# A change to a kernel

A Trainium2 kernel in raw Bass. Each change is traced through the code before it is run; then its result is given, and at the end why.

## The inputs

From the reference program:

~~~python
D_MODEL = 1024
BATCH = 1
SEQ = 256
DEPTH = 2
N_HEADS = 16
HEAD_DIM = D_MODEL // N_HEADS
N_KV_GROUPS = 4
HEADS_PER_GROUP = N_HEADS // N_KV_GROUPS
N_BRANCH = 3
CMP_LEN = 32
CMP_STRIDE = 16
CMP_HIDDEN = 4 * HEAD_DIM
SLC_LEN = 64
SLC_TOP_N = 16
WINDOW = 512
Q_BLOCK = 64
D_FF = 2816
CONV_WIDTH = 3
RMS_EPS = 1e-6
NEG_INF = -1e30
FORCE_SCORE = 1e30
GRID_W = 64
CTX_LEN = 256
N_MIXERS = 3
Q_BLOCK_2 = 128
ROPE_BASE = 10000.0
NORM_EPS = 1e-6
DIFF_DH = 64
DIFF_HEADS = D_MODEL // (2 * DIFF_DH)
GQA_DH = 128
GQA_HEADS = D_MODEL // GQA_DH
GQA_KV_HEADS = max(GQA_HEADS // 4, 1)
GQA_GROUP = GQA_HEADS // GQA_KV_HEADS
GLA_HEADS = 4
GLA_DK = D_MODEL // 2
GLA_DV = D_MODEL
GLA_DK_H = GLA_DK // GLA_HEADS
GLA_DV_H = GLA_DV // GLA_HEADS
GLA_GATE_RANK = 16
GLA_TAU = 16.0
GLA_CHUNK = 64
FFN_HIDDEN = ((8 * D_MODEL // 3 + 255) // 256) * 256
N_A = len(range(0, DEPTH, N_MIXERS))
N_B = len(range(1, DEPTH, N_MIXERS))
N_C = len(range(2, DEPTH, N_MIXERS))
def setup_inputs(seed=0):
    out = dict(first_inputs(seed))
    for name, value in second_inputs(seed + 1).items():
        if name != "x":
            out[name + "_2"] = value
    return out
def setup_inputs(seed=0):
    import zlib
    import numpy as np
    out = dict(_drawn_inputs(seed))
    spreads = {}
    factors = {'ada_b': 2.814,
     'kv_norm_g': 3.07,
     'kv_ada_b': 8.0,
     'cmp_pos': 3.199,
     'ada_b_2': 5.0,
     'norm1_g_2': 8.0,
     'norm2_g_2': 8.0,
     'diff_q_norm_2': 8.0,
     'diff_k_norm_2': 8.0,
     'diff_lambda_q1_2': 64.0,
     'diff_lambda_k1_2': 64.0,
     'diff_lambda_q2_2': 8.0,
     'diff_lambda_k2_2': 8.0,
     'diff_subln_2': 8.0,
     'gqa_q_norm_2': 8.0,
     'gqa_k_norm_2': 8.0}
    for name, (base, spread) in spreads.items():
        noise = np.random.default_rng([zlib.crc32(name.encode()), seed]).standard_normal(out[name].shape)
        drawn = base * np.exp(spread * noise) if base else spread * noise
        out[name] = jnp.asarray(drawn.astype(out[name].dtype))
    for name, factor in factors.items():
        out[name] = (out[name] * factor).astype(out[name].dtype)
    return out
~~~

## The kernel

This version passes the check below. Parts that the changes do not touch are left out, as marked.

~~~python
from contextlib import ExitStack, contextmanager
import concourse.bass as bass
import numpy as np
from concourse import mybir
F32 = mybir.dt.float32
F32R = mybir.dt.float32r
ALU = mybir.AluOpType
ACT = mybir.ActivationFunctionType
AX_X = mybir.AxisListType.X
P = 128
D = 1024
KC = D // P
# ... lines 13 to 15 left out
UNIT = 2048
WCOL = UNIT // KC
RING = 3
# ... lines 19 to 41 left out
    def done(self, ins, sem, label=None, by=1):
        ins.then_inc(sem, by)
        self.now[sem.name] = self.now.get(sem.name, 0) + by
        if label is not None:
            assert label not in self.marks, label
            self.marks[label] = self.now[sem.name]
    def at(self, label):
        return 1 if self.known is None else self.known[label]
def trace(nc, t, io, out, stop):
    ctx = ExitStack()
    with ctx:
# ... lines 53 to 57 left out
        w_hi = sb("w_hi", [P, RING, UNIT], F32R)
        w_lo = sb("w_lo", [P, RING, UNIT], F32R)
        ada = sb("ada", [P, ADA_RING, UNIT])
        xs = sb("xs", [P, 4, D])
        h_hi = sb("h_hi", [P, KC * 512], F32R)
        h_lo = sb("h_lo", [P, KC * 512], F32R)
        mid = sb("mid", [P, FC * 512])
# ... lines 65 to 70 left out
        modv = sb("modv", [P, 32, 16])
        modc = sb("modc", [P, 3, 16])
# ... lines 73 to 107 left out
        pe_s = sem("pe_s")
        dve_s = sem("dve_s")
        act_s = sem("act_s")
        pool_s = sem("pool_s")
# ... lines 112 to 155 left out
        def mv(s, j):
            return VECS.index(s["v0"] + j)
        def bias_col(p):
            v = VECS[p]
            if v < 9:
                return col_at["ada_b"] + v * KC
            if v < 11:
                return col_at["kv_ada_b"] + (v - 9) * KC
            if v < 20:
                return col_at["ada_b"] + (v - 2) * KC
            return col_at["ada_b_2"] + (v - 20) * KC
# ... lines 167 to 175 left out
        def norm_col(layer, sub, which):
            return col_at["norm_g"] + ((layer * 3 + sub) * 2 + which) * KC
        plan = [("prologue",)]
        N = dict(unit=0, vec=2, chunk=0, bstep=0, silu=0, step=[0, 0, 0])
        def add(kind, w_in, w_out, T, nvec, v0, g_pre, g_post, weight, steps, parts, bsteps, Td=None):
            hb, slots = (2048, 0) if len(subs) in (4, 5, 6) else (0, 0 if (Td or T) == 512 else 2048)
            s = dict(n=len(subs), kind=kind, Td=Td or T, hb=hb, slots=slots, A=1 if len(subs) == 4 else 0, xb=0 if T == 256 and len(subs) not in (3, 4) else 4, cs=(1, 0) if kind == "diff" else (0, 1),
                     ks=[3, 4, 5, 6, 7, 0, 1, 2] if kind == "diff" else list(range(KC)), w_in=w_in, w_out=w_out, T=T, v=N["vec"], nvec=nvec, v0=v0, dv=len(subs) in (0, 1, 2, 4, 6, 8), u=N["unit"], c=N["chunk"],
                     b=N["bstep"], sc=N["silu"], sb=list(N["step"]), g_pre=g_pre, g_post=g_post, weight=weight,
# ... lines 185 to 194 left out
        subs = []
        half, one = 0.5, 1.0
        add("ffn", io["ffn_w_in"][0, 0], io["ffn_w_out"][0, 0], 256, 5, 0, norm_col(0, 0, 0), norm_col(0, 0, 1), half, 11, 2, 11)
        add("conv", io["a_w_in"][0], io["a_w_out"][0], 256, 2, 3, norm_col(0, 1, 0), norm_col(0, 1, 1), one, 4, 3, 4)
        add("ffn", io["ffn_w_in"][0, 1], io["ffn_w_out"][0, 1], 256, 5, 6, norm_col(0, 2, 0), norm_col(0, 2, 1), half, 11, 2, 11)
        add("kv", io["kv_w"], None, 256, 0, 9, col_at["kv_norm_g"], None, one, 6, 1, 0)
        add("ffn", io["ffn_w_in"][1, 0], io["ffn_w_out"][1, 0], 256, 5, 11, norm_col(1, 0, 0), norm_col(1, 0, 1), half, 11, 2, 11)
        add("nsa", io["b_w_in"][0], io["b_w_out"][0], 256, 6, 14, norm_col(1, 1, 0), norm_col(1, 1, 1), one, 5, 1, 4)
        add("ffn", io["ffn_w_in"][1, 1], io["ffn_w_out"][1, 1], 256, 3, 17, norm_col(1, 2, 0), norm_col(1, 2, 1), half, 11, 2, 11)
        add("diff", io["diff_w_in_2"][0], io["diff_w_out_2"][0], 512, 0, 20, col_at["norm1_g_2"], None, one, 12, 1, 4)
        add("ffn", io["ffn_w_gu_2"][0], io["ffn_w_down_2"][0], 512, 3, 23, col_at["norm2_g_2"], None, one, 11, 2, 11)
        add("gqa", io["gqa_w_in_2"][0], io["gqa_w_out_2"][0], 512, 0, 26, col_at["norm1_g_2"] + KC, None, one, 6, 1, 4, Td=256)
        add("ffn", io["ffn_w_gu_2"][1], io["ffn_w_down_2"][1], 256, 1, 29, col_at["norm2_g_2"] + KC, None, one, 11, 2, 11)
        subs = subs[:stop]
# ... lines 209 to 265 left out
        class Wide:
            def __init__(w, s):
                w.diff = s["kind"] == "diff"
                w.dh = 64 if w.diff else 128
                w.hh = WCOL // w.dh
# ... lines 271 to 287 left out
            def nat(w, n):
                return mid[:, 8192 + n % 2 * D:8192 + n % 2 * D + w.tiles(n) * WCOL]
# ... lines 290 to 332 left out
        def h32(s, k, tt):
            o = D if tt and not s["A"] else 4 * D
            return mid[:, o + k * P:o + (k + 1) * P]
        def groups(s, tt):
            return ((0, 4), (4, 4)) if tt == 0 and not s["A"] else ((0, 1), (1, 1), (2, 2), (4, 2), (6, 2))
        def group_of(s, k, tt):
            return max(k0 for k0, n in groups(s, tt) if k0 <= k)
        def h32_group(s, k0, n, tt):
            o = D if tt and not s["A"] else 4 * D
            return mid[:, o + k0 * P:o + (k0 + n) * P].rearrange("p (k c) -> p k c", c=P)
        def h_group(buf, s, k0, n, tt):
            a = buf[:, s["hb"] + k0 * s["T"]:s["hb"] + (k0 + n) * s["T"]]
            return a.rearrange("p (k t) -> p k t", t=s["T"])[:, :, tt * P:(tt + 1) * P]
        def h32_pair(k):
            return mid[:, 6 * D + k * 256:6 * D + (k + 1) * 256].rearrange("p (t c) -> p t c", t=2)
        def xt(s, tt, k):
            return bank[(s["xb"] + 2 * tt + k // 4) % 8][:, k % 4 * P:(k % 4 + 1) * P]
# ... lines 350 to 352 left out
        def h_at(buf, s, k, tt, n=1):
            o = s["hb"] + k * s["T"] + tt * P
            return buf[:, o:o + n * P]
        def st(kind, tt, j):
            return norm_s[:, 4 * kind + tt, j:j + 1]
        def lo_mark(s, k, c=None):
            if s["T"] == 256:
                return (f"s{s['n']}", "lo", group_of(s, k, 1), 1)
            return (f"s{s['n']}", "lo", k, 1 if c is None else c)
        def early_half(s):
            return s is not None and s["kind"] == "diff"
        def tight(s):
            return s["n"] > 0 and s["T"] == 256 and not s["A"]
        def early_upd(prev):
            return prev["n"] + 1 < len(subs) and tight(subs[prev["n"] + 1])
        def second_pairs(s):
# ... lines 369 to 376 stand in the diff
            n = int(np.prod(shape))
            a = mid[:, at[0]:at[0] + n]
            at[0] += n
            return a
        kT = keep(2, GROUPS, 256).rearrange("p (b g t) -> p b g t", b=2, g=GROUPS)
        vn = keep(2, 2, 256).rearrange("p (b k c) -> p b k c", b=2, k=2)
        kcT = keep(NB)
        vc = keep(GROUPS * DH)
        dist = keep(2, 256).rearrange("p (t s) -> p t s", t=2)
# ... lines 386 to 403 left out
        qT = mid[:, 2048:4096].rearrange("p (c t) -> p c t", c=KC)
# ... lines 405 to 441 left out
        def _(sp):
# ... lines 443 to 463 left out
            def col_unit(w, c0):
                return w[:, bass.ds(c0, WCOL)].rearrange("(k p) n -> p k n", p=P)
# ... lines 466 to 474 left out
            for k in range(RING):
                if k == 2:
                    sp.wait_ge(ada_used, 4)
                load_unit(k, subs[0]["w_in"][:, k % 2 * FF + k // 2 * WCOL:k % 2 * FF + (k // 2 + 1) * WCOL].rearrange("(k p) n -> p k n", p=P), KC)
# ... lines 479 to 515 left out
            for s in subs:
                u = s["u"]
                if s["kind"] == "ffn":
                    first = ada_src(s["v"])
                    later = ada_src(s["v"] + 1) if s["nvec"] > 1 else (None, 0)
                    def block3(k0, i):
                        for k in range(3):
                            c0 = k * WCOL if i is None else i * (3 * WCOL) + k * WCOL
                            c1 = FF + k * WCOL if i is None else i * (3 * WCOL) + (FF + k * WCOL)
                            if i is not None or u + 2 * k >= RING:
                                load_unit(u + 2 * k, col_unit(s["w_in"], c0), KC, i, 6)
                            if i is not None or u + 2 * k + 1 >= RING:
                                load_unit(u + 2 * k + 1, col_unit(s["w_in"], c1), KC, i, 6)
                            k_vec = (1, 2) if after_kv(s) and i is None else (0, 2) if s["dv"] else (0, 1)
                            if k in k_vec and has_vec(s, i):
                                src, j0 = first if i is None else (later[0], later[1] - 1)
                                load_vec(s["v"], src, j0, k_vec.index(k), i)
                    for_steps(sp, s, block3)
                    for k in (9, 10):
                        load_unit(u + 2 * k, col_unit(s["w_in"], k * WCOL), KC)
                        load_unit(u + 2 * k + 1, col_unit(s["w_in"], FF + k * WCOL), KC)
# ... lines 537 to 539 left out
                elif s["kind"] == "conv":
# ... lines 541 to 543 left out
                    for n in range(12):
                        load_unit(u, col_unit(s["w_in"], (1, 2, 0)[n % 3] * D + n // 3 * WCOL), KC)
# ... lines 546 to 550 left out
                elif s["kind"] in ("kv", "nsa", "diff", "gqa"):
                    if s["kind"] in ("diff", "gqa"):
                        load_tables(s)
                    for k in range(s["units"]):
                        if s["kind"] == "nsa" and k == 4:
                            load_unit(u + k, s["w_in"][:, D:D + 48].rearrange("(k p) n -> p k n", p=P), KC, n=48)
                        else:
                            load_unit(u + k, col_unit(s["w_in"], k * WCOL), KC)
# ... lines 559 to 571 left out
        def _(pool):
# ... lines 573 to 597 left out
                t.done(g.memset(seen_c[:, tt, :], 1.0), pool_s, ("seen0", tt))
                pool.wait_ge(pool_s, t.at(("seen0", tt)))
                t.done(g.tensor_copy(dist_c[:, tt, :], iota_t[:, 0:N_CMP]), pool_s, ("distc0", tt))
                pool.wait_ge(pool_s, t.at(("distc0", tt)))
                for buf, fill in ((dist_c, MASKED), (seen_c, 0.0)):
                    last = g.affine_select(out=buf[:, tt, :], in_=buf[:, tt, :], compare_op=ALU.is_ge, fill=fill,
                                           base=-first_end, pattern=[[-CMP_STRIDE, N_CMP]], channel_multiplier=1)
                t.done(last, pool_s, ("distances", tt))
                pool.wait_ge(pool_s, t.at(("distances", tt)))
# ... lines 607 to 612 stand in the diff
                tag = f"s{s['n']}"
                pool.wait_ge(act_s, t.at((tag, "hi", k, c)))
                hi = h_at(h_hi, s, k, 2 * c, 2).bitcast(F32).rearrange("p (t c) -> p t c", t=2)
                dst = h_at(h_lo, s, k, 2 * c, 2).rearrange("p (t c) -> p t c", t=2)
                t.done(g.tensor_tensor(dst, h32_pair(k), hi, ALU.subtract), pool_s, (tag, "lo", k, c))
            def nsa_pool(tag):
                for J, (g_, tt, br, nk) in enumerate(nsa_jobs):
                    pool.wait_ge(dve_s, t.at((tag, "coef", J)))
                    pr = nsa_probs(J)[:, :, 0:nk]
                    cf = n_stat(J, 4).unsqueeze(2).broadcast_to([P, R, nk])
                    t.done(g.tensor_tensor(pr, pr, cf, ALU.mult), pool_s, (tag, "scaled", J))
# ... lines 624 to 632 stand in the diff
                            lo_pair(s, k, c)
                if s["kind"] == "nsa":
                    nsa_pool(f"s{s['n']}")
        @block.scalar
        def _(act):
            a = nc.scalar
            def split(n, i=None, per=0):
                if i is None and n >= n_units:
                    return
# ... lines 642 to 646 left out
                a.copy(w_hi[:, s, :], stage[:, s, :]).then_inc(hi_done, 1)
            def mid_split(s, j, i=None, first=False):
                T = s["Td"]
                o = s["slots"]
                slot = j % RING
# ... lines 652 to 668 left out
                a.copy(h_hi[:, o + slot * 2 * T:o + (slot + 1) * 2 * T], mid[:, bass.ds(c, 2 * T)]).then_inc(mhi_done, 1)
            def y_stats(s, tt):
# ... lines 671 to 681 left out
                t.done(a.activation(st(0, tt, 3), st(0, tt, 1), ACT.Sqrt, scale=1.0 / D, bias=st(0, tt, 2)), act_s, (tag, "root", tt))
            def x_norm(prev, s, tt):
# ... lines 684 to 700 left out
                t.done(a.activation(st(1, tt, 3), st(1, tt, 1), ACT.Sqrt, scale=1.0 / D, bias=st(1, tt, 2)), act_s, (tag, "xroot", tt))
                if tight(s):
                    return
                act.wait_ge(dve_s, t.at((tag, "rstd", tt)))
                t.done(a.activation(xn(tt)[:, 512:1024], xs[:, tt, 512:1024], ACT.Copy, scale=st(1, tt, 4)), act_s, (tag, "xnb", tt))
            def affine(s, k):
                tag = f"s{s['n']}"
                act.wait_ge(pe_s, t.at((tag, "tr", 0, k // 4)))
                t.done(a.activation(h32(s, k, 0), xt(s, 0, k), ACT.Identity, scale=modc[:, s["A"], k:k + 1],
                                    bias=modv[:, mv(s, 0), k:k + 1]), act_s, (tag, "h32", k, 0))
            def hi(s, k0, n, tt):
# ... lines 712 to 717 stand in the diff
                dst = h_at(h_hi, s, k, 2 * c, 2).rearrange("p (t c) -> p t c", t=2)
                t.done(a.copy(dst, h32_pair(k)), act_s, (tag, "hi", k, c))
            def first_half(prev, s):
                for tt in (2, 3):
                    x_norm(prev, s, tt)
                for k in s["ks"][0:5]:
                    hi_pair(s, k, 1)
            def boundary(prev, s):
                n_prev = prev["Td"] // P if prev and prev["bsteps"] else 0
# ... lines 727 to 734 left out
                else:
# ... lines 736 to 738 left out
                    act.wait_ge(dve_s, t.at((tag, "A", 0)))
                    for n_, (k0, n) in enumerate(groups(s, 0)):
                        for k in range(k0, k0 + n):
                            affine(s, k)
                        hi(s, k0, n, 0)
                        for g0, m_ in groups(s, 1)[3 * n_:3 * n_ + 3]:
                            hi(s, g0, m_, 1)
                    split(nu + 1)
                for tt in range(n_prev):
                    y_stats(prev, tt)
                    if tt == n_prev - 1 and s["T"] == 512:
                        act.wait_ge(w_used, nu)
                        for k in s["ks"][5:] if early_half(s) else s["ks"][0:2]:
                            hi_pair(s, k, s["cs"][0])
                    if tight(s) and tt == 1:
                        act.wait_ge(dve_s, t.at((tag, "A", 0)))
                        for k in range(4, KC):
                            affine(s, k)
                    x_norm(prev, s, tt)
                if tight(s):
# ... lines 759 to 765 stand in the diff
                            hi_pair(s, k, s["cs"][0])
                    for k in s["ks"]:
                        hi_pair(s, k, s["cs"][1])
                if n_prev:
                    split(nu + 1)
            tables_used = []
            def table(func):
                n = len(tables_used)
# ... lines 774 to 783 left out
            def kv_act(s, tag):
                u = s["u"]
                for n in range(6):
                    split(u + n + AHEAD)
                    if n in (0, 2) and s["n"] + 1 < len(subs):
                        for k0, m_ in groups(subs[s["n"] + 1], n // 2):
                            hi(subs[s["n"] + 1], k0, m_, n // 2)
# ... lines 791 to 801 left out
            def cmp_act(j):
                if j == 0:
                    act.wait_ge(dve_s, t.at("cmp_gin"))
                    t.done(a.activation(hx2, hx3, ACT.Tanh, scale=GELU_SCALE), act_s, "cmp_tanh")
# ... lines 806 to 813 left out
            def nsa_act(s, tag):
                u = s["u"]
                act.wait_ge(dve_s, t.at("q_scale"))
                for n in range(4):
                    split(u + n + AHEAD)
                    for q in range(2):
                        act.wait_ge(*unit_part(s, tag, n, q))
                        t.done(a.activation(qT[:, 2 * n + q, :], bank[2 * (n % 2) + q][:, 0:256], ACT.Copy,
                                            scale=q_scale[:, 2 * n + q:2 * n + q + 1]), act_s, (tag, "ev", n, q))
                split(u + 4 + AHEAD)
                act.wait_ge(w_used, u + 5)
                t.done(a.activation(gsig[:, :, :], bank[0][:, 0:96].rearrange("p (t c) -> p t c", t=2), ACT.Exp, scale=-1.0), act_s, (tag, "gexp"))
                jobs = nsa_jobs
                for J in range(len(jobs) + 5):
                    if J - 5 in nsa_closes:
# ... lines 829 to 831 left out
                        o = mid[:, 0:2048].rearrange("p (c t) -> p c t", c=KC)[:, 2 * g:2 * g + 2, tt * P:(tt + 1) * P]
                        t.done(a.copy(o, o_bank(K).rearrange("p (c q) -> p c q", c=2)), act_s, (tag, "o", K))
                    if J < len(jobs):
                        g, tt, br, nk = jobs[J]
                        pr = nsa_probs(J)
                        act.wait_ge(dve_s, t.at((tag, "bias", J)))
                        if br == 0:
                            ins = a.activation(pr[:, :, 0:nk], pr[:, :, 0:nk], ACT.Exp, scale=-1.0)
                        else:
                            for r in range(R):
                                ins = a.activation(pr[:, r, 0:nk], pr[:, r, 0:nk], ACT.Exp, scale=-1.0,
                                                   bias=n_stat(J, 0)[:, r:r + 1], accum_out=n_stat(J, 1)[:, r:r + 1])
                        t.done(ins, act_s, (tag, "exp", J))
                    if 0 <= J - 3 < len(jobs):
# ... lines 846 to 850 left out
                        act.wait_ge(pe_s, t.at((tag, "slot", n)))
# ... lines 852 to 854 left out
            def wide_act(s, tag):
# ... lines 856 to 859 left out
                for n in range(s["units"] + 1):
                    if n < s["units"]:
# ... lines 862 to 864 left out
                        for half in halves:
# ... lines 866 to 871 left out
                            else:
                                c0 = (n - w.nk) * WCOL
                                dst = w.v[:, 2 * half:2 * half + 2, c0:c0 + WCOL]
                                b = b.rearrange("p (k c) -> p k c", k=2)
                            t.done(a.copy(dst, b), act_s, (tag, "ev", n, half))
                        if n < w.nk:
# ... lines 878 to 880 left out
                            t.done(a.activation(w.sq[:, 0:nt * WCOL], w.nat(n), ACT.Square), act_s, (tag, "sq", n))
# ... lines 882 to 897 left out
            def diff_act(s, tag, w):
                jobs = diff_jobs
                for J in range(len(jobs) + 4):
# ... lines 901 to 905 left out
                    if J < len(jobs):
                        h, tt, k0 = jobs[J]
                        b, nk = J % 2, (4 - k0) * P
# ... lines 909 to 911 left out
                        for m_ in range(2):
                            ins = a.activation(probs_d[(J + 2) % 4][m_][:, 0:nk], bank[2 * b + m_][:, 0:nk], ACT.Exp,
                                               bias=d_max(J, slice(m_, m_ + 1)), accum_out=d_den(J, m_))
# ... lines 915 to 928 left out
                t.done(a.activation(ada_row[:, 64:96], ada_row[:, 32:64], ACT.Sqrt, scale=1.0 / P), act_s, (tag, "oroot"))
                gate(s, tag, 1)
                for h in range(8):
                    act.wait_ge(pe_s, t.at((tag, "ot", h)))
                    t.done(a.activation(mid[:, h * 512:(h + 1) * 512], bank[h % 4][:, :], ACT.Copy, scale=SUBLN), act_s, (tag, "evo", h))
# ... lines 934 to 936 left out
            def gqa_act(s, tag, w):
                jobs = gqa_jobs
                for J in range(len(jobs) + 3):
                    if J < len(jobs):
# ... lines 941 to 944 left out
                        t.done(a.activation(probs_g[b], bank[b][:, :], ACT.Exp, bias=astat[:, b, 1, 0:1],
# ... lines 946 to 959 left out
            for b, name in enumerate(("c", "c_2")):
                a.activation(cond[:, b, :, 0], bank[7][:, col_at[name]:col_at[name] + KC], ACT.Silu)
            t.done(a.activation(cond[:, 1, :, 1], bank[7][:, col_at["c_ctx_2"]:col_at["c_ctx_2"] + KC], ACT.Silu), act_s, "cond")
            table(ACT.Sqrt)
            t.marks["small_rows"] = load_rows(act, pieces[3:], rows_landed)
            for si, s in enumerate(subs):
                tag = f"s{si}"
                if s["A"] == 0:
# ... lines 968 to 1024 left out
        def _(dve):
            v = nc.vector
            def split(n, i=None, per=0):
# ... lines 1028 to 1031 left out
                v.tensor_tensor(w_lo[:, s, :], stage[:, s, :], w_hi[:, s, :].bitcast(F32), ALU.subtract).then_inc(lo_done, 1)
            def mid_split(s, j, i=None):
                T = s["Td"]
                o = s["slots"]
                slot = j % RING
                c = 2 * j * T if i is None else i * (2 * RING * T) + 2 * j * T
                r = slice(o + slot * 2 * T, o + (slot + 1) * 2 * T)
                dve.wait_ge(mhi_done, s["b"] + j + 1 + (0 if i is None else i * RING))
                v.tensor_tensor(h_lo[:, r], mid[:, bass.ds(c, 2 * T)], h_hi[:, r].bitcast(F32), ALU.subtract).then_inc(mlo_done, 1)
# ... lines 1041 to 1043 left out
            def vec_col(vi, i=None, z=5, o=0):
                dve.wait_ge(ada_sum, rv(vi) + 1 + (0 if i is None else i))
                src = bank[z][:, o:o + 16].rearrange("p (c s h) -> p s h c", c=4, s=2)
                for st in range(2):
                    if i is None:
                        dst, b = modv[:, vi, 8 * st:8 * st + 8], cols[:, bias_col(vi):bias_col(vi) + 8]
                    else:
                        flat = modv[:, :, :].rearrange("p v c -> p (v c)")
# ... lines 1052 to 1055 left out
            def acc_ops(vi, ks, i=None):
                b = 0 if VECS[vi] < 20 else 1
                for kk in ks:
# ... lines 1059 to 1061 left out
                    if k == 0 or kk == ks[0]:
# ... lines 1063 to 1073 left out
            def acc_col(vi, z, i=None):
# ... lines 1075 to 1081 left out
                for c in range(streams(vi)):
# ... lines 1083 to 1085 left out
                    if i is None:
                        dst, b = modv[:, vi, 8 * c:8 * c + 8], cols[:, bias_col(vi):bias_col(vi) + 8]
                    else:
                        dst = modv[:, :, :].rearrange("p v c -> p (v c)")[:, bass.ds(i * 16 + ((vi - 1) * 16 + 8 * c), 8)]
# ... lines 1090 to 1093 left out
            def mod_in(s, tag):
                dve.wait_ge(ada_col, max(rv(mv(s, 0)), rv(mv(s, 1))) + 1)
                for st in range(s["T"] // 256):
                    g = cols[:, s["g_pre"]:s["g_pre"] + 8]
                    t.done(v.scalar_tensor_tensor(out=modc[:, s["A"], 8 * st:8 * st + 8], in0=modv[:, mv(s, 1), 8 * st:8 * st + 8],
                                                  scalar=1.0, in1=g, op0=ALU.add, op1=ALU.mult), dve_s, (tag, "A", st))
# ... lines 1100 to 1138 left out
                        t.done(v.tensor_tensor(x, upd(h), x, ALU.add), dve_s, (tag, "x", tt, h))
            def x_norm(s, tt, meanwhile=()):
                tag = f"s{s['n']}"
                for f in meanwhile[0:1]:
                    f()
                mean(1, tt, (tag, "xss", tt, 0), (tag, "xmean0", tt))
                for f in meanwhile[1:]:
                    f()
                inverse(1, tt, (tag, "xroot", tt), (tag, "rstd", tt))
# ... lines 1148 to 1165 stand in the diff
            def affine_pair(s, k, c):
                tag = f"s{s['n']}"
                for tt in (2 * c, 2 * c + 1):
                    dve.wait_ge(pe_s, t.at((tag, "tr", tt, k // 4)))
                if c == s["cs"][1]:
                    dve.wait_ge(pool_s, t.at((tag, "lo", k, s["cs"][0])))
                t.done(v.tensor_scalar(h32_pair(k), xt_pair(c, k), modc[:, s["A"], 8 * c + k:8 * c + k + 1],
                                       modv[:, mv(s, 0), 8 * c + k:8 * c + k + 1], ALU.mult, ALU.add), dve_s, (tag, "h32", k, c))
            def lo_pair(s, k, c):
                tag = f"s{s['n']}"
                dve.wait_ge(act_s, t.at((tag, "hi", k, c)))
                hi = h_at(h_hi, s, k, 2 * c, 2).bitcast(F32).rearrange("p (t c) -> p t c", t=2)
                dst = h_at(h_lo, s, k, 2 * c, 2).rearrange("p (t c) -> p t c", t=2)
                t.done(v.tensor_tensor(dst, h32_pair(k), hi, ALU.subtract), dve_s, (tag, "lo", k, c))
            def first_half(s):
                mod_in(s, f"s{s['n']}")
                for tt in (2, 3):
                    x_norm(s, tt)
                for k in s["ks"]:
                    affine_pair(s, k, 1)
            def boundary(prev, s):
                n_prev = prev["Td"] // P if prev and prev["bsteps"] else 0
                if s is None:
                    for tt in range(n_prev):
                        y_update(prev, tt)
# ... lines 1191 to 1197 stand in the diff
                else:
                    dve.wait_ge(dve_s, t.at((tag, "A", 0)))
                    for f in one[8:12]:
                        f()
                    split(nu)
                    for f in one[12:]:
                        f()
                    split(nu + 1)
                for tt in range(n_prev):
                    y_update(prev, tt)
                    if s["T"] == 256:
                        x_norm(s, tt, one[0:4] if tt == 1 else (lambda: None, lambda: upd_second(prev)))
# ... lines 1210 to 1213 left out
                if n_prev:
                    for f in one[8:] if s["T"] == 256 else pair if n_prev == 2 else pair[4:]:
                        f()
                    if second_pairs(s):
                        for k in s["ks"]:
                            lo_pair(s, k, s["cs"][1])
                    split(nu + 1)
            def gate(s, tag, st):
                if st == 0:
                    dve.wait_ge(ada_col, rv(mv(s, 2)) + 1)
                gv = modv[:, mv(s, 2), 8 * st:8 * st + 8]
                if s["post"]:
                    t.done(v.scalar_tensor_tensor(out=modc[:, 2, 8 * st:8 * st + 8], in0=gv, scalar=s["weight"],
                                                  in1=cols[:, s["g_post"]:s["g_post"] + 8], op0=ALU.mult, op1=ALU.mult), dve_s, (tag, "G", st))
            def kv_dve(s, tag):
                u = s["u"]
                for n in range(6):
                    split(u + n + AHEAD)
                    if n in (0, 2) and s["n"] + 1 < len(subs):
                        for k in range(KC):
                            affine(subs[s["n"] + 1], k, n // 2, tag)
# ... lines 1235 to 1263 left out
            def nsa_dve(s, tag):
# ... lines 1265 to 1277 left out
                for J in range(len(jobs) + 3):
                    if J < len(jobs):
# ... lines 1280 to 1282 left out
                        if J >= 6:
                            dve.wait_ge(pe_s, t.at((tag, "slot", last_slot(J - 6))))
                        for r in range(R):
                            dve.wait_ge(pe_s, t.at((tag, "s", 2 * g + (tt if br else 0), r)))
                            ins = v.tensor_tensor_reduce(out=pr[:, r, 0:nk], in0=nsa_score(J, r), in1=d, scale=-slope(g, r), scalar=3.0e38,
                                                         op0=ALU.add, op1=ALU.min, accum_out=n_stat(J, 0)[:, r:r + 1])
                            t.done(ins, dve_s, (tag, "least", J, r))
                        if br == 0:
                            dve.wait_ge(dve_s, t.at((tag, "least", J, R - 1)))
                            least = n_stat(J, 0).unsqueeze(2).broadcast_to([P, R, nk])
                            t.done(v.tensor_tensor(pr[:, :, 0:nk], pr[:, :, 0:nk], least, ALU.subtract), dve_s, (tag, "bias", J))
                        else:
                            t.marks[(tag, "bias", J)] = t.now["dve_s"]
# ... lines 1296 to 1314 left out
                    if 0 <= J - 3 < len(jobs) and jobs[J - 3][3] > P:
# ... lines 1316 to 1319 left out
                        dve.wait_ge(pe_s, t.at((tag, "slot", n)))
# ... lines 1321 to 1323 left out
            def wide_dve(s, tag):
# ... lines 1325 to 1328 left out
                if w.diff:
# ... lines 1330 to 1334 left out
                    t.done(v.scalar_tensor_tensor(out=NEG_LAM, in0=stat[:, 29:30], scalar=-LAMBDA_INIT, in1=stat[:, 28:29],
                                                  op0=ALU.add, op1=ALU.subtract), dve_s, (tag, "lam"))
# ... lines 1337 to 1342 left out
                def make_tables(k):
                    cg, sg, gain = w.tables(4 * k)
                    for tt in range(2):
# ... lines 1346 to 1348 left out
                        for a_ in range(2):
                            for part in range(2):
                                o = a_ * 2 * q4 + part * q4
                                out_ = sg[:, tt * 256:(tt + 1) * 256].rearrange("p (h d) -> p h d", h=hh)[:, :, o:o + q4]
                                sin = flat_diag[:, 256 + tt * dh + o:256 + tt * dh + o + q4].unsqueeze(1).broadcast_to([P, hh, q4])
                                g0 = a_ * 2 * q4 + (1 - part) * q4
# ... lines 1355 to 1358 left out
                for n in range(s["units"]):
                    split(u + n + AHEAD)
                    if n < w.nk:
# ... lines 1362 to 1366 left out
                        t.done(v.reduce_sum(flat_astat[:, 0:k], w.sq[:, 0:nt * WCOL].rearrange("p (n d) -> p n d", d=dh), AX_X), dve_s, (tag, "rsum", n))
# ... lines 1368 to 1376 left out
                        if nt == 4:
                            c3 = nat[:, 512:1024].rearrange("p (t c) -> p t c", t=2)
                            v.tensor_tensor(c3, c3, gain.unsqueeze(1).broadcast_to([P, 2, WCOL]), ALU.mult)
# ... lines 1380 to 1392 left out
            def diff_dve(s, tag, w):
# ... lines 1394 to 1397 left out
                for J in range(len(jobs) + 1):
                    if J < len(jobs):
                        h, tt, k0 = jobs[J]
                        b, nk = J % 2, (4 - k0) * P
# ... lines 1402 to 1449 left out
            for c in range(KC):
# ... lines 1451 to 1461 left out
            for si, s in enumerate(subs):
                tag = f"s{si}"
                if s["A"] == 0:
# ... lines 1465 to 1514 left out
                elif s["kind"] == "conv":
                    w0 = col_at["a_conv"]
                    for j in range(4):
# ... lines 1518 to 1524 left out
                        for q in range(2):
# ... lines 1526 to 1541 left out
                            w = lambda m: cols[:, w0 + m * KC + k:w0 + m * KC + k + 1]
# ... lines 1543 to 1590 left out
        def _(pe):
# ... lines 1592 to 1618 left out
            def acc_sum(vi, z, i=None):
                pe.wait_ge(acc_s, acc_base(vi) + (8 if i is None else i * 8))
                pe.wait_ge(ada_col, rv(vi) + (0 if i is None else i - 1))
                for st in range(streams(vi)):
                    for c in range(KC):
# ... lines 1624 to 1629 left out
            def cols_product(s, dst, slot, q, first=False):
                T, ks = s["T"], s["ks"]
                if first and T == 512:
                    tag = f"s{s['n']}"
                    pe.wait_ge(dve_s, t.at((tag, "h32", ks[3], s["cs"][1])))
                    for part in range(2):
                        for k in ks:
                            h0 = s["hb"] + k * T
                            wh = w_hi[:, slot, k * WCOL + q * P:k * WCOL + (q + 1) * P]
                            wl = w_lo[:, slot, k * WCOL + q * P:k * WCOL + (q + 1) * P]
                            if part == 0:
                                pe.wait_ge(act_s, t.at((tag, "hi", k, s["cs"][1])))
                                m.matmul(dst[:, 0:T], wh, h_hi[:, h0:h0 + T], start=(k == ks[0]), stop=False)
                                m.matmul(dst[:, 0:T], wl, h_hi[:, h0:h0 + T], start=False, stop=False)
                            else:
                                pe.wait_ge(pool_s, t.at((tag, "lo", k, s["cs"][0])))
# ... lines 1646 to 1651 stand in the diff
                            pe.wait_ge(act_s, t.at((f"s{s['n']}", "hi", group_of(s, k, 1), 1)))
                            h0 = s["hb"] + k * T
                            wh = w_hi[:, slot, k * WCOL + q * P:k * WCOL + (q + 1) * P]
                            wl = w_lo[:, slot, k * WCOL + q * P:k * WCOL + (q + 1) * P]
# ... lines 1656 to 1663 stand in the diff
                            ins = m.matmul(dst[:, 0:T], wh, h_lo[:, h0:h0 + T], start=False, stop=(k == KC))
                    return ins
                for k in ks:
                    if first:
                        pe.wait_ge(pool_s, t.at(lo_mark(s, k)))
                    h0 = s["hb"] + k * T
                    wh = w_hi[:, slot, k * WCOL + q * P:k * WCOL + (q + 1) * P]
                    wl = w_lo[:, slot, k * WCOL + q * P:k * WCOL + (q + 1) * P]
                    m.matmul(dst[:, 0:T], wh, h_hi[:, h0:h0 + T], start=(k == ks[0]), stop=False)
                    m.matmul(dst[:, 0:T], wh, h_lo[:, h0:h0 + T], start=False, stop=False)
                    ins = m.matmul(dst[:, 0:T], wl, h_hi[:, h0:h0 + T], start=False, stop=(k == ks[-1]))
                return ins
            def turn(s, tt):
                tag = f"s{s['n']}"
                for h in range(2):
                    pe.wait_ge(*((dve_s if tight(s) else act_s, t.at((tag, "xnb", tt))) if h else (dve_s, t.at((tag, "xn", tt)))))
                    for k in range(4 * h, 4 * h + 4):
                        ins = m.transpose(xt(s, tt, k), xn(tt)[:, k * P:(k + 1) * P], ident[:, :])
                    t.done(ins, pe_s, (tag, "tr", tt, h))
            def gate(s, tag, c):
                if s["post"]:
                    gv = modc[:, 2, 8 * c:8 * c + 8]
                    pe.wait_ge(dve_s, t.at((tag, "G", c)))
                else:
                    gv = modv[:, mv(s, 2), 8 * c:8 * c + 8]
                    pe.wait_ge(ada_col, max(rv(mv(s, 2)), rv(s["v"] + 2) if s["dv"] else 0) + 1)
# ... lines 1690 to 1695 left out
            def down(s, tag, after, after_s):
# ... lines 1697 to 1710 left out
                def products(j, i, tt, kcs=(0, 1), halves=((0, 1),)):
                    slot, ms = (u + j) % RING, j % RING
                    for hs in halves:
                        for kc in kcs:
                            first = i is None and j == 0 and kc == 0
                            last = j == nb - 1 and kc == 1 and i is None
                            r = o + (2 * ms + kc) * T + tt * P
                            passes = ((h_hi, w_hi), (h_hi, w_lo), (h_lo, w_hi))
                            for n, (a_, w_) in enumerate(passes):
                                for h in hs:
                                    ins = m.matmul(y_bank(T, tt, h)[:, :], a_[:, r:r + P],
                                                   w_[:, slot, kc * D + h * 512:kc * D + (h + 1) * 512],
                                                   start=first and n == 0, stop=last and n == 2)
# ... lines 1724 to 1765 left out
            def rows_product(s, tag, dst, slot, tt, width, first):
                T, ks = s["T"], s["ks"]
                if first and second_pairs(s):
                    tag = f"s{s['n']}"
                    pe.wait_ge(dve_s, t.at((tag, "h32", ks[3], s["cs"][0])))
                    for part in range(2):
                        for k in ks:
                            r = slice(s["hb"] + k * T + tt * P, s["hb"] + k * T + (tt + 1) * P)
                            c = slice(k * width, (k + 1) * width)
                            if part == 0:
                                pe.wait_ge(act_s, t.at((tag, "hi", k, s["cs"][0])))
                                m.matmul(dst, h_hi[:, r], w_hi[:, slot, c], start=(k == ks[0]), stop=False)
                                m.matmul(dst, h_hi[:, r], w_lo[:, slot, c], start=False, stop=False)
                            else:
                                pe.wait_ge(pool_s, t.at((tag, "lo", k, s["cs"][0])))
                                ins = m.matmul(dst, h_lo[:, r], w_hi[:, slot, c], start=False, stop=(k == ks[-1]))
                    return ins
                if first and T == 512 and tt // 2 == s["cs"][0]:
# ... lines 1784 to 1791 stand in the diff
                    m.matmul(dst, h_hi[:, r], w_hi[:, slot, c], start=(k == ks[0]), stop=False)
                    m.matmul(dst, h_hi[:, r], w_lo[:, slot, c], start=False, stop=False)
                    ins = m.matmul(dst, h_lo[:, r], w_hi[:, slot, c], start=False, stop=(k == ks[-1]))
                return ins
            def kv_pe(s, tag):
                u, T = s["u"], s["T"]
                for n in range(6):
                    pe.wait_ge(lo_done, u + n + 1)
                    if n == 1:
                        pe.wait_ge(ada_col, rv(subs[s["n"] - 1]["v"] + 4) + 1)
                    for q in range(2):
# ... lines 1803 to 1806 left out
                        if n in (3, 5):
                            ins = rows_product(s, tag, bank[2 * (n % 2)][:, q * 256:(q + 1) * 256], (u + n) % RING, q, WCOL, False)
# ... lines 1809 to 1818 left out
            def cmp_first(tag):
# ... lines 1820 to 1823 left out
                pe.wait_ge(pool_s, t.at(lo_mark(subs[4], KC - 1)))
                for q in range(2):
                    for c in range(KC):
                        for kv in range(2):
                            ins = m.matmul(bank[4][64 * kv:64 * kv + 64, 0:256], blk_in(kv, q * KC + c), cmp_weight(q, kv, c),
                                           start=(q == 0 and c == 0), stop=(q == 1 and c == KC - 1), tile_position=(0, 64 * kv))
                            if c == KC - 1:
# ... lines 1831 to 1849 left out
            def nsa_pe(s, tag):
# ... lines 1851 to 1876 left out
                for J in range(len(jobs) + 4):
# ... lines 1878 to 1891 left out
                    if 0 <= J - 3 < len(jobs):
# ... lines 1893 to 1895 left out
                        for kt in range((nk + P - 1) // P):
# ... lines 1897 to 1901 left out
                            t.done(ins, pe_s, (tag, "slot", n))
# ... lines 1903 to 1929 left out
            def wide_pe(s, tag):
                w, u = Wide(s), s["u"]
                for n in range(s["units"] + 1):
                    if n < s["units"]:
# ... lines 1934 to 1936 left out
                        if n == 1 and not w.diff:
                            pe.wait_ge(dve_s, t.at(lo_mark(s, s["ks"][-1], s["cs"][1])))
                        for tt in order:
# ... lines 1940 to 1942 left out
                            ins = rows_product(s, tag, w.out_bank(n, half)[:, tt % 2 * WCOL:(tt % 2 + 1) * WCOL],
                                               (u + n) % RING, tt, WCOL, n == 0 and tt % 2 == 0)
# ... lines 1945 to 1951 left out
                    if 0 <= i < w.nk:
# ... lines 1953 to 1955 left out
                        for c in range(2):
                            for tt in range(w.tiles(i)):
                                o = tt * WCOL + c * P
# ... lines 1959 to 1966 left out
                for J in range(len(jobs) + lag + 1):
                    if J < len(jobs):
                        h, tt, k0 = jobs[J]
# ... lines 1970 to 1972 left out
                        if w.diff:
                            for m_ in range(2):
                                r = slice(64 * m_, 64 * m_ + 64)
                                ins = m.matmul(bank[2 * b + m_][:, 0:(4 - k0) * P], w.qT[r, h, tt * P:(tt + 1) * P],
                                               w.kT[r, h, k0 * P:512], start=True, stop=True)
# ... lines 1978 to 1980 left out
                    if 0 <= J - lag < len(jobs):
                        i = J - lag
                        h, tt, k0 = jobs[i]
# ... lines 1984 to 1987 left out
                        for kt in range(4 - k0):
# ... lines 1989 to 1993 left out
                    if 0 <= J - lag - 1:
                        i = J - lag - 1
                        h, tt, k0 = jobs[i]
# ... lines 1997 to 2042 left out
            for si, s in enumerate(subs):
                tag = f"s{si}"
                u, c, T = s["u"], s["c"], s["T"]
                def up_step(j, i, parts, banks, first, also=None):
                    k = 0 if i is None else i * 3
                    for part in range(parts):
                        n = u + parts * j + part
                        pe.wait_ge(lo_done, n + 1 + k * parts)
                        for q in range(2):
# ... lines 2052 to 2062 left out
                            ins.then_inc(w_used if q else part_done[part], 1)
# ... lines 2064 to 2066 left out
                if s["kind"] == "ffn":
                    def block3(j0, i):
                        for j in range(3):
                            first = i is None and j == 0
# ... lines 2071 to 2153 left out
~~~

## The check

Each version is built for the chip and then run in the instruction-level simulator with its race detector on. The run must end, and the outputs must be finite and agree with the reference within bounds. A version can fail by a data race, a semaphore race, a deadlock, NaN or inf, wrong values, a read of memory that it has not written, or a refusal by the build. The simulator fills memory that was never written with NaN and refuses most reads of bytes that still belong to an earlier tile. The race detector takes semaphore waits and drains, with what follows from them, as order. Queue order serves between TensorE's matmuls and transposes, except in the row-tile case below; on another engine it does not order a compute instruction's write after an earlier compute instruction's read, whatever the distance. It also counts as data races, when nothing orders them, two engines on one PSUM bank and 32-partition quadrant, reads included; two matmuls from different row tiles of one tiling mode into one bank and quadrant; and two Pool instructions in which different Q7 cores both read or both write the same 16 partitions, the cores being counted from each operand's start partition. A wait on an engine's compute instruction covers its earlier compute instructions. Most reads of SBUF or PSUM bytes last written under another tensor's name are refused, padding included.

## Change 1, to the kernel above

~~~diff
--- before.py
+++ after.py
@@ -369,8 +369,11 @@
             return s["T"] == 512 and not early_half(s)
         def on_act(s, k, tt):
             return tt == 0 and s["T"] == 256 and (s["n"] == 0 or tight(s) and k >= 4)
-        def lo_second(s, k0, tt):
-            return tight(s) and tt == 0 and k0 == 4
+        def slices(s):
+            return [4, 5, 6, 7, 0, 1, 2, 3] if tight(s) else list(range(KC))
+        def lo_groups(s, tt):
+            g = groups(s, tt)
+            return g[3:] + g[:3] if tight(s) and tt else g
         KEEP = FC * 256
         at = [KEEP]
         def keep(*shape):
@@ -607,6 +610,8 @@
             def lo(s, k0, n, tt):
                 tag = f"s{s['n']}"
                 pool.wait_ge(act_s, t.at((tag, "hi", k0, tt)))
+                if tight(s) and tt == 1 and k0 < 4:
+                    pool.wait_ge(dve_s, t.at((tag, "h32", k0 + n - 1, tt)))
                 t.done(g.tensor_tensor(h_group(h_lo, s, k0, n, tt), h32_group(s, k0, n, tt),
                                        h_group(h_hi, s, k0, n, tt).bitcast(F32), ALU.subtract), pool_s, (tag, "lo", k0, tt))
             def lo_pair(s, k, c):
@@ -624,9 +629,8 @@
             for s in subs:
                 if s["T"] == 256:
                     for tt in range(2):
-                        for k0, n in groups(s, tt):
-                            if not lo_second(s, k0, tt):
-                                lo(s, k0, n, tt)
+                        for k0, n in lo_groups(s, tt):
+                            lo(s, k0, n, tt)
                 else:
                     for c in s["cs"][0:1] if second_pairs(s) else s["cs"]:
                         for k in s["ks"]:
@@ -712,6 +716,13 @@
                 tag = f"s{s['n']}"
                 act.wait_ge(act_s if on_act(s, k0, tt) else dve_s, t.at((tag, "h32", k0 + n - 1, tt)))
                 t.done(a.copy(h_group(h_hi, s, k0, n, tt), h32_group(s, k0, n, tt)), act_s, (tag, "hi", k0, tt))
+            def hi_turned(s, k0, n):
+                tag = f"s{s['n']}"
+                act.wait_ge(pe_s, t.at((tag, "tr", 1, 0)))
+                for k in range(k0, k0 + n):
+                    ins = a.activation(h_at(h_hi, s, k, 1), xt(s, 1, k), ACT.Identity, scale=modc[:, s["A"], k:k + 1],
+                                       bias=modv[:, mv(s, 0), k:k + 1])
+                t.done(ins, act_s, (tag, "hi", k0, 1))
             def hi_pair(s, k, c):
                 tag = f"s{s['n']}"
                 act.wait_ge(dve_s, t.at((tag, "h32", k, c)))
@@ -759,7 +770,10 @@
                     for k0, n in groups(s, 0):
                         hi(s, k0, n, 0)
                     for k0, n in groups(s, 1):
-                        hi(s, k0, n, 1)
+                        if k0 < 4:
+                            hi_turned(s, k0, n)
+                        else:
+                            hi(s, k0, n, 1)
                 if n_prev and s["T"] == 512:
                     if not early_half(s):
                         for k in s["ks"][2:]:
@@ -1148,18 +1162,16 @@
                 t.done(v.tensor_scalar(xn(tt)[:, 0:512], xs[:, tt, 0:512], st(1, tt, 4), None, ALU.mult), dve_s, (tag, "xn", tt))
                 if tight(s):
                     t.done(v.tensor_scalar(xn(tt)[:, 512:1024], xs[:, tt, 512:1024], st(1, tt, 4), None, ALU.mult), dve_s, (tag, "xnb", tt))
-                if tight(s) and tt == 1:
-                    dve.wait_ge(act_s, t.at((tag, "hi", 4, 0)))
-                    t.done(v.tensor_tensor(h_group(h_lo, s, 4, 4, 0), h32_group(s, 4, 4, 0),
-                                           h_group(h_hi, s, 4, 4, 0).bitcast(F32), ALU.subtract), dve_s, (tag, "lo", 4, 0))
             def affine(s, k, tt, src_tag):
                 tag = f"s{s['n']}"
                 dve.wait_ge(pe_s, t.at((src_tag, "tr", tt, k // 4)))
+                if tight(s) and tt == 1 and k < 4:
+                    dve.wait_ge(act_s, t.at((tag, "hi", 2, 1)))
                 if s["A"]:
                     if tt:
                         dve.wait_ge(pool_s, t.at((tag, "lo", group_of(s, k, 0), 0)))
                     else:
-                        dve.wait_ge(dve_s if k >= 4 else pool_s, t.at((src_tag, "lo", group_of(subs[s["n"] - 1], k, 0), 0)))
+                        dve.wait_ge(pool_s, t.at((src_tag, "lo", group_of(subs[s["n"] - 1], k, 0), 0)))
                         dve.wait_ge(pool_s, t.at((src_tag, "lo", group_of(subs[s["n"] - 1], k, 1), 1)))
                 t.done(v.tensor_scalar(h32(s, k, tt), xt(s, tt, k), modc[:, s["A"], k:k + 1], modv[:, mv(s, 0), k:k + 1], ALU.mult, ALU.add),
                        dve_s, (tag, "h32", k, tt))
@@ -1191,7 +1203,7 @@
                     return
                 tag = f"s{s['n']}"
                 nu = s["u"]
-                one = [lambda k=k, tt=tt: affine(s, k, tt, tag) for tt in range(2) for k in range(KC)]
+                one = [lambda k=k, tt=tt: affine(s, k, tt, tag) for tt in range(2) for k in (slices(s) if tt else range(KC))]
                 pair = [lambda k=k, c=c: affine_pair(s, k, c) for c in (s["cs"][1:] if early_half(s) else s["cs"]) for k in s["ks"]]
                 if n_prev:
                     split(nu)
@@ -1646,6 +1658,20 @@
                                 pe.wait_ge(dve_s, t.at((tag, "lo", k, s["cs"][1])))
                                 ins = m.matmul(dst[:, 0:T], wh, h_lo[:, h0:h0 + T], start=False, stop=(k == ks[-1]))
                     return ins
+                if first and tight(s):
+                    for part in range(2):
+                        for k in slices(s) if part else ks:
+                            h0 = s["hb"] + k * T
+                            wh = w_hi[:, slot, k * WCOL + q * P:k * WCOL + (q + 1) * P]
+                            wl = w_lo[:, slot, k * WCOL + q * P:k * WCOL + (q + 1) * P]
+                            if part == 0:
+                                pe.wait_ge(act_s, t.at((f"s{s['n']}", "hi", group_of(s, k, 1), 1)))
+                                m.matmul(dst[:, 0:T], wh, h_hi[:, h0:h0 + T], start=(k == ks[0]), stop=False)
+                                m.matmul(dst[:, 0:T], wl, h_hi[:, h0:h0 + T], start=False, stop=False)
+                            else:
+                                pe.wait_ge(pool_s, t.at(lo_mark(s, k)))
+                                ins = m.matmul(dst[:, 0:T], wh, h_lo[:, h0:h0 + T], start=False, stop=(k == 3))
+                    return ins
                 if first and T == 256:
                     for k in range(KC + 1):
                         if k < KC:
@@ -1656,8 +1682,6 @@
                             m.matmul(dst[:, 0:T], wh, h_hi[:, h0:h0 + T], start=(k == 0), stop=False)
                             m.matmul(dst[:, 0:T], wl, h_hi[:, h0:h0 + T], start=False, stop=False)
                         if k:
-                            if lo_second(s, k - 1, 0):
-                                pe.wait_ge(dve_s, t.at((f"s{s['n']}", "lo", 4, 0)))
                             pe.wait_ge(pool_s, t.at(lo_mark(s, k - 1)))
                             h0 = s["hb"] + (k - 1) * T
                             wh = w_hi[:, slot, (k - 1) * WCOL + q * P:(k - 1) * WCOL + (q + 1) * P]
@@ -1784,8 +1808,6 @@
                     pe.wait_ge(pool_s, t.at(lo_mark(s, ks[-1], tt // 2)))
                 for k in ks:
                     if first:
-                        if lo_second(s, k, 0):
-                            pe.wait_ge(dve_s, t.at((f"s{s['n']}", "lo", 4, 0)))
                         pe.wait_ge(pool_s, t.at(lo_mark(s, k, tt // 2 if T == 512 else None)))
                     r = slice(s["hb"] + k * T + tt * P, s["hb"] + k * T + (tt + 1) * P)
                     c = slice(k * width, (k + 1) * width)
~~~

### Trace

1. Hunks in order.
- Helpers: `lo_second` goes. `slices` is 4..7,0..3 when tight. `lo_groups` rotates the tt=1 groups to (4,2),(6,2),(0,1),(1,1),(2,2).
- Pool `lo`: adds a dve_s wait on h32 for tight, tt=1, k0<4.
- Pool loop: every group now runs on Pool, (4,4) of tt=0 included.
- ACT `hi_turned`: writes `h_hi` for tt=1, k<4 straight from PSUM bank xb+2, reading modc and modv.
- ACT boundary: calls it for k0=0,1,2.
- DVE `x_norm`: loses its subtraction into h_lo.
- DVE `affine`: waits for ACT ("hi",2,1) when tight, tt=1, k<4. The s4 wait moves to pool_s.
- DVE `one`: tt=1 order is 4..7,0..3.
- PE `cols_product`: new tight two-part branch. The old dve_s lo waits go there and in `rows_product`.

2. Which subs are tight? T=256, n>0, not A gives 1, 2, 3, 5, 6, 10. None is diff, so `ks` is 0..7. Sub 0 and sub 4 keep natural order. Sub 0's `one[8:12]` and `one[12:]` are unchanged.

3. DVE and ACT cycle? In x_norm(1) DVE runs `one[0:4]` (h32 0..3 of tt=0), then xn and xnb of tt=1, then `one[8:]`: k=4,5,6,7, whose waits are only PE ("tr",1,1). Then k=0 waits for ACT ("hi",2,1). ACT runs affine 4..7 of tt=0, x_norm(1), hi(0,0), which needs h32(3,0), hi(4,0) on its own work, then hi_turned 0, 1, 2, which need only ("tr",1,0). Nothing before hi(2,1) on ACT needs a DVE h32 of tt=1. ACT's hi(4,1) then needs h32(5,1), issued before DVE's blocked k=0. The chain has no loop.

4. Do ACT and DVE meet in a PSUM bank? With xb=0, tt=1: k<4 is bank 2 and k≥4 is bank 3. With xb=4 (kv) they are 6 and 7. ACT reads 2 in hi_turned while DVE reads 3. DVE enters bank 2 only after `dve.wait_ge(act_s, t.at((tag, "hi", 2, 1)))`, the last turned group. PE's h=1 transposes go to bank 3 while ACT reads 2, and DVE waits for ("tr",1,1). Bank 1 (tt=0, k≥4) is ACT's alone, as `one[4:8]` stays unused for a tight sub.

5. Does hi_turned have its scalars? It reads modc[:,0,k] and modv[:,mv,k]. ACT waited for ("A",0) at `if tight(s) and tt == 1`, and mod_in itself waits for the ada_col of both vectors. A later mod_in on DVE follows h32(0..3,1), which waited for hi(2,1), so its overwrite is ordered after these reads.

6. Operand legality and bytes. An ACT activation with PSUM input and per-partition scale and bias writes SBUF; the kernel already copies into F32R h_hi on ACT. `h_at(h_hi, s, k, 1)` starts at hb+k*256+128 and takes 128 columns, exactly h_group's tt=1 part. xt is [128,128], so the shapes match. Groups (0,1),(1,1),(2,2) cover k 0..3, and labels hi 0,1,2 exist once, because hi() is called only for 4 and 6.

7. Is the value split still sound? hi rounds an ACT fused result, while h32 is DVE's mult then add. Lo is h32 minus the stored hi, so hi+lo reproduces h32 whatever rounding hi had.

8. Pool inputs. For k0=4,6 hi waited on h32(k0+1,1), so ("hi",k0,1) carries both inputs. For k0=0,1,2 hi no longer implies h32, and `pool.wait_ge(dve_s, t.at((tag, "h32", k0 + n - 1, tt)))` supplies it: h32 0, 1, 3. For (4,4) of tt=0, ACT wrote both h32 and hi, and Pool waits for hi(4,0). The Pool order of tt=1, 4,6,0,1,2, matches DVE's production order, so Pool does not block a producer.

9. Is Pool's write of h_lo (4,4,0) ordered after old PE reads? hi(4,0) follows ACT affine, which waits for ("tr",0,1); those PE transposes come after the previous sub's use of the hb region. The previous down product uses the slots region: s1 hb 0 against s0 slots 2048; s5 hb 2048 against s4 slots 0; s10 hb 0 against gqa slots 2048. They are disjoint (at most 1536 columns each). ACT's earlier-starting write to h_hi has the same cover through ("tr",1,0).

10. The new PE branch. Part 0, k=0: waits ("hi",0,1), `start` true. k=3: group 2. k=7: group 6. tt=0 hi precedes on ACT, and a wait on a later ACT instruction covers it. Part 1 runs 4,5,6,7,0,1,2,3, each waiting `lo_mark(s, k)` on Pool, which also covers both tt=0 los issued earlier. `stop=(k == 3)` is the last trip. All 24 products occur: two hi passes for eight k and one lo pass for eight k. wh for part 1 is recomputed per k.

11. Does the reordering weaken a wait that relied on k=7 being last? After the first product, PE has seen lo(2,1), hence h32(3,1), the last DVE affine. So nsa's n=1 products into banks 2 and 3 come after both readers. nsa n=0 q=0 uses bank 0: its last reader is h32(3,0), covered by hi(0,0) before hi(0,1). Bank 1 was read by ACT earlier. kv products stay in low banks while xt uses 4..7. The ffn and conv dst banks are left out; their first matmul formerly started once h32(0,1) was done with DVE still in banks 2 and 3, so only those two banks matter, and that exposure is not new.

12. rows_product, tight and first: k=0 waits lo(0,1). Pool had waited hi(0,1), and all tt=0 los precede it on Pool. k=4 waits lo(4,1), and lo(4,0) came before that. The removed dve_s wait has no remaining producer and no remaining need. `lo_mark(subs[4], KC - 1)` in cmp_first names sub 4, whose order is natural, so it still means the last lo.

13. Sub 4 in kv: h32 of A sits at 4D for both tt. Its tt=0 affine overwrites kv's tt=0 h32, read by Pool lo(0,0) and lo(4,0). The changed line waits pool_s for group_of(k,0), and label ("lo",4,0) now exists on pool_s. The neighbouring tt=1 wait remains. s4's reads of banks 4..7 come later on DVE than h32(3,1), so ACT is out of bank 6.

14. mid reuse. h32 tt=1 at D..2D is written for k=4 first, after ("tr",1,1), meaning that all transposes have read xn, wherever xn lies (left out). Apart from sub 4's affine in step 13, later writers over h32 in the body follow products that waited for all Pool los. Left-out lines could name the old dve label, but no printed one does.

15. Weighing: no fault found. The riskiest access is ACT's direct read of bank xb+2 next to DVE's affine on the same bank, closed by the DVE wait for ("hi",2,1). Second is Pool's read of h32 no longer implied by hi, closed by the added dve_s wait. The residual risk is in left-out bank choices and waits. The forecast is a pass.

Verdict before the run: it passes the check (chance of passing: 86 in 100).

### Result

The version passed the check. It also gave the right result on a Trainium2 chip.

## Why change 1 passed

A near version failed with a data race:

~~~text
RaceCondition: Single-core race (core 0)
READ(mid) without proper synchronization with prior op WRITE(mid) which is DVE instruction #184, but this READ is only synchronized with DVE instructions through #183.
Prior Instruction I-4851 : DVE TensorScalarPtr wait:S[act_s]>=50 out=[dt.float32@mid_set+1024:[[11264, 128], [1, 128]]] in=[dt.float32@bank_set+1024:[[4096, 128], [1, 128]], dt.float32@modc_set:[[48, 128], [1, 1]], dt.float32@modv_set+48:[[512, 128], [1, 1]]] op0=AluOpType.mult reverse0=False op1=AluOpType.add reverse1=False apply_transpose=False is_tensor_scalar_addr=False is_scalar_tensor_tensor=False is_tensor_tensor_scan=False negate_second_output=False  update:S[dve_s]++1
[cut]
~~~

From that version to this one:

~~~diff
--- before.py
+++ after.py
@@ -611,4 +611,6 @@
                 tag = f"s{s['n']}"
                 pool.wait_ge(act_s, t.at((tag, "hi", k0, tt)))
+                if tight(s) and tt == 1 and k0 < 4:
+                    pool.wait_ge(dve_s, t.at((tag, "h32", k0 + n - 1, tt)))
                 t.done(g.tensor_tensor(h_group(h_lo, s, k0, n, tt), h32_group(s, k0, n, tt),
                                        h_group(h_hi, s, k0, n, tt).bitcast(F32), ALU.subtract), pool_s, (tag, "lo", k0, tt))
~~~

The riskiest spot is Pool's `lo` for slices 0 to 3 of tt=1. It subtracts the stored `h_hi` from `h32_group` in `mid`. Formerly ACT's `hi` copied `h_hi` out of `mid` after waiting for DVE's `h32`, so Pool's wait for `hi` carried that write too. `hi_turned` fills `h_hi` straight from PSUM and waits only for `("tr", 1, 0)`, so its mark says nothing about DVE's write to `mid`. Indeed, DVE's `affine` itself waits for `("hi", 2, 1)` before it starts these slices.

The added `pool.wait_ge(dve_s, t.at((tag, "h32", k0 + n - 1, tt)))` restores the edge, covering slices 0, 1 and 3 for the groups starting at 0, 1 and 2.

Without it, the near version raced. The message names a DVE write to `mid_set+1024`, which is column D, slice 0 of tt=1. It takes its input from `bank_set+1024`, bank 2, after `act_s>=50`. The reader is not named, but is likely Pool's `lo(0, 1)`. It knew DVE only through #183, likely slice 7, learned through `hi(6, 1)`.

The rule that a read must be ordered after the write, by waits or drains and what follows from them, comes from the check; the message says that this order was missing. The PSUM side holds because DVE enters bank 2 only after ACT's last turned read.

The trace in hindsight. Step 8 decided it: it saw that `hi` no longer implies `h32` and named the added wait, with slices 0, 1 and 3. Step 14 ranked nothing, and step 15 put the bank 2 access first and this one second; the near run shows only the second to be a race once unguarded. Removing the bank 2 wait is not run. Step 9 errs in one number: its 1536 columns fit the slots region (RING * 2 * 256), while the hb region takes KC * 256 = 2048. The regions still do not overlap, since one starts at 0 and the other at 2048. Step 11 rested on left-out bank choices for the ffn and conv products, and step 14 on the unseen place of `xn` and on left-out lines for the old label; the pass settles these for the simulator, and the right result on the chip is reported separately.

To carry over. When a producer is changed to take its input from PSUM instead of from an SBUF copy, check every consumer that still reads the copy and had its order only through that producer's mark; it needs some other order after the copy's write, such as its own wait on the copy's writer.
